# A change to a kernel

A Trainium2 kernel in Tile for eight cores. Each change is traced through the code before it is run; then its result is given, and at the end why.

## The inputs

From the reference program:

~~~python
D_MODEL = 2048
BATCH = 1
SEQ = 256
DEPTH = 1
GRID_W = 64
PLE_DIM = 256
D_ATTN = D_MODEL // 2
D_CONV = D_MODEL - D_ATTN
N_HEADS = 8
HEAD_DIM = D_ATTN // N_HEADS
N_CONV_GROUPS = 8
CONV_W = 3
WIN_ROWS_MAX = 8
WIN_COLS = 16
D_FF = 5632
RMS_EPS = 1e-6
D_IN = 3 * D_ATTN + 3 * D_CONV
kernel_name = 'hybrid_natten_shortconv_macaron_block'
_first_inputs = setup_float32
_narrow_inputs = setup_float32
~~~

The reference program's inputs, by name, type and shape, before any split over the cores:

~~~text
x: bfloat16 [1, 256, 2048]
p: bfloat16 [1, 1, 256, 256]
ffn1_norm: bfloat16 [1, 2048]
ffn1_wg: bfloat16 [1, 2048, 5632]
ffn1_wu: bfloat16 [1, 2048, 5632]
ffn1_wd: bfloat16 [1, 5632, 2048]
mix_norm: bfloat16 [1, 2048]
w_in: bfloat16 [1, 2048, 6144]
rpb: bfloat16 [1, 8, 15, 31]
conv_w: bfloat16 [1, 3, 1024]
conv_b: bfloat16 [1, 1024]
attn_out_norm: bfloat16 [1, 1024]
conv_out_norm: bfloat16 [1, 1024]
w_out: bfloat16 [1, 2048, 2048]
ffn2_norm: bfloat16 [1, 2048]
ffn2_wg: bfloat16 [1, 2048, 5632]
ffn2_wu: bfloat16 [1, 2048, 5632]
ffn2_wd: bfloat16 [1, 5632, 2048]
ple_norm: bfloat16 [1, 2048]
ple_w_gate: bfloat16 [1, 2048, 2048]
ple_w_proj: bfloat16 [1, 256, 2048]
final_norm: bfloat16 [2048]
~~~

## The kernel

This version passes the check below.

~~~python
from concourse import mybir, bass
BF = mybir.dt.bfloat16
F32 = mybir.dt.float32
R8 = ("core_a", "core_b", "hbm")
PR = ("core_a", "core_b")
AF = mybir.ActivationFunctionType
OP = mybir.AluOpType
AX = mybir.AxisListType
def input_shard_spec():
    col = (None, None, R8)
    return {
        "x": col, "ffn1_wg": col, "ffn1_wu": col, "ffn1_wd": col,
        "ffn2_wg": col, "ffn2_wu": col, "ffn2_wd": col,
        "ffn1_norm": (None, R8), "mix_norm": (None, R8), "ffn2_norm": (None, R8),
        "ple_norm": (None, R8), "final_norm": (R8,),
        "w_in": (None, None, "hbm"),
        "rpb": (None, PR, None, None), "conv_w": (None, None, PR), "conv_b": (None, PR),
        "attn_out_norm": (None, PR), "conv_out_norm": (None, PR),
        "w_out": col, "ple_w_gate": col, "ple_w_proj": col,
    }
def kernel(tc, ins, outs):
    nc = tc.nc
    pid = nc.sync.partition_id()
    with (
        tc.tile_pool(name="sb", bufs=1) as sb,
        tc.tile_pool(name="wk", bufs=2) as wk,
        tc.tile_pool(name="ps", bufs=1, space=bass.MemoryType.PSUM) as ps,
        tc.tile_pool(name="pm", bufs=2, space=bass.MemoryType.PSUM) as pm,
        tc.tile_pool(name="dr", bufs=1, space=bass.MemoryType.DRAM) as dr,
    ):
        T = lambda shape, dt, name: sb.tile(shape, dt, name=name, tag=name)
        W = lambda shape, dt, name: wk.tile(shape, dt, name=name, tag=name)
        turn = [0]
        def big(i=None, shape=(128, 512), dt=F32):
            if i is None:
                i = turn[0]
                turn[0] = (i + 1) % 6
            return ps.tile(list(shape), dt, name=f"big{i}", tag=f"big{i}")
        sml = lambda: pm.tile([128, 512], F32, name="sml", tag="sml")
        xall = T([128, 2, 256], BF, "xall")
        nc.sync.dma_start(out=xall[:], in_=ins["x"][0].rearrange("(h t) c -> t h c", t=128))
        prx = T([2, 128], BF, "prx")
        zw = T([128, 512], BF, "zw")
        nc.vector.memset(zw[:], 0.0)
        tb = T([128, 1], F32, "tb")
        nc.vector.memset(tb[:], 0.0)
        def table(f):
            nc.scalar.activation(tb[:], tb[:], f)
        def warm(n, cols=512):
            z = sml()
            for _ in range(n):
                nc.tensor.matmul(z[:, 0:cols], lhsT=zw[:, 0:128], rhs=zw[:, 0:cols], start=True, stop=True)
        prm = T([20, 128], BF, "prm")
        nc.vector.memset(prm[:], 0.0)
        two = lambda a: a.rearrange("(a c) -> a c", c=128)
        nc.scalar.dma_start(out=prx[:], in_=two(ins["ffn1_norm"][0]))
        table(AF.Silu)
        gfin = T([128, 256], BF, "gfin")
        pt = T([128, 2, 256], BF, "pt")
        padr = T([14, 128], BF, "padr")
        nc.vector.memset(padr[:], 0.0)
        onesb = T([128, 1], BF, "onesb")
        nc.vector.memset(onesb[:], 1.0)
        onesf = T([128, 128], F32, "onesf")
        nc.vector.memset(onesf[:], 1.0)
        idf = T([128, 128], F32, "idf")
        nc.gpsimd.memset(idf[:], 1.0)
        nc.gpsimd.affine_select(out=idf[:], in_=idf[:], pattern=[[1, 128]], compare_op=OP.is_equal,
                                fill=0.0, base=0, channel_multiplier=-1)
        idb = T([128, 128], BF, "idb")
        nc.vector.tensor_copy(idb[:], idf[:])
        mhalf = T([128, 2], F32, "mhalf")
        nc.vector.memset(mhalf[:], -0.5)
        mtab = T([128, 8, 2], F32, "mtab")
        nc.vector.memset(mtab[:], 0.0)
        mt4 = mtab[:].rearrange("p (a b) c -> p a (b c)", b=2)
        nc.vector.memset(mt4[:, :, 0:1], 1.0)
        nc.vector.memset(mt4[:, :, 3:4], 1.0)
        mk = T([128, 1, 2], F32, "mk")
        hT = [T([128, 8, 129], F32, f"hT{h}") for h in range(2)]
        hF = T([128, 8, 129], F32, "hF")
        sT = [T([128, 8, 256], BF, f"sT{h}") for h in range(2)]
        gT0 = sT[0][:, :, 0:128]
        gT1 = T([128, 8, 65], F32, "gT1")
        win = T([128, 3, 16, 256], BF, "win")
        hidT = [T([128, 8, 768], BF, f"hidT{h}") for h in range(2)]
        bufs = hT + sT + hidT + [hF, gT1]
        hT = [hT] * 4
        wgu = T([128, 16, 1408], BF, "wgu")
        hid = [T([128, 6, 128], BF, f"hid{h}") for h in range(2)]
        ust = [T([128, 6, 128], BF, f"us{h}") for h in range(2)]
        for h in range(2):
            nc.vector.memset(ust[h][64:128, 5, :], 0.0)
        wo = T([128, 16, 256], BF, "wo")
        wpj = T([128, 2, 256], BF, "wpj")
        kp = lambda a: a.rearrange("(k p) c -> p k c", p=128)
        recent = []
        SYNC = mybir.DependencyInfo(mybir.DependencyClass.Sync, mybir.DependencyReason.DATA)
        def ld(out, in_, cap=8, after=None):
            d = nc.sync.dma_start(out=out, in_=in_)
            if after is not None:
                tc.add_manual_dep(d.ins, after.ins.name, SYNC, reason="load window")
            if len(recent) >= cap:
                tc.add_manual_dep(d.ins, recent[-cap].ins.name, SYNC, reason="loads in flight")
            recent.append(d)
        def load_ffn(i, ks, **kw):
            n = f"ffn{i + 1}_"
            for k in ks:
                ld(wgu[:, k:k + 2, 0:704], kp(ins[n + "wg"][0])[:, k:k + 2, :], **kw)
                kw.pop("after", None)
                ld(wgu[:, k:k + 2, 704:1408], kp(ins[n + "wu"][0])[:, k:k + 2, :], **kw)
        def load_wd(i, t, **kw):
            d = ins[f"ffn{i + 1}_wd"][0]
            for R in range(8):
                r0 = R * 704 + t * 384
                n = (3, 2)[t]
                ld(wds[i][:, R, t * 3:t * 3 + n, :], kp(d[r0:r0 + n * 128, :]), **kw)
                kw.pop("after", None)
            if t:
                ld(wds[i][0:64, :, 5, :], d.rearrange("(r h) c -> h r c", h=704)[640:704], **kw)
        def new_wd(i):
            w = T([128, 8, 6, 256], BF, "wd")
            nc.gpsimd.memset(w[64:128, :, 5, :], 0.0)
            wds.append(w)
        wds = []
        wiv = ins["w_in"][0].rearrange("(k p) (s c) -> p k s c", p=128, s=3)
        def load_in(sec, i, **kw):
            k = i * 4
            ld(win[:, sec, k:k + 4, :], wiv[:, k:k + 4, sec, bass.ds((pid // 2) * 256, 256)], **kw)
        def load_out(**kw):
            for k in range(0, 16, 4):
                ld(wo[:, k:k + 4], kp(ins["w_out"][0])[:, k:k + 4], **kw)
        load_ffn(0, (0,))
        pcx = T([128, 2], F32, "pcx")
        hs = [T([128, 256], F32, f"hs{h}") for h in range(2)]
        with tc.collective(replica_groups=[list(range(8))], shared_outs=[b[:] for b in bufs], sems=24) as cc, tc.manual_schedule():
            free = list(cc.sems)
            def gather(dst, src):
                dst = dst[:] if not isinstance(dst, bass.AP) else dst
                sem = free.pop()
                inc = cc.remote_dma_broadcast_einops(dst, src, remote_sem=sem, repeat="R p f -> S p R f")
                cc.wait_inc(sem, inc, acquire=[dst])
            def send_pl(s, hf, g):
                plf = W([128, 129], F32, "pl")
                pl = plf[:, 0:128].bitcast(BF)
                for j in range(2):
                    nc.vector.tensor_scalar(pl[:, j * 128:(j + 1) * 128], hs[hf][:, j * 128:(j + 1) * 128],
                                            col(g + j), None, OP.mult)
                sq = W([128, 256], BF, "sq")
                nc.scalar.activation(sq[:], hs[hf][:], AF.Square)
                def finish():
                    sp = sml()
                    for j in range(2):
                        nc.tensor.matmul(sp[:, 0:1], lhsT=sq[:, j * 128:(j + 1) * 128], rhs=onesb[:], start=j == 0, stop=j == 1)
                    ev = nc.vector.tensor_copy(plf[:, 128:129], sp[:, 0:1])
                    gather(hT[s][hf], plf[:])
                    return ev
                return finish
            def diag(colt):
                dg = W([128, 128], F32, "dg")
                nc.vector.tensor_scalar(dg[:], idf[:], colt, None, OP.mult)
                return dg
            def bcast(dg, name):
                rp = sml()
                nc.tensor.matmul(rp[:, 0:128], lhsT=onesf[:], rhs=dg[:], start=True, stop=True)
                row = T([128, 128], F32, name)
                nc.vector.tensor_copy(row[:], rp[:, 0:128])
                return row
            def rms_col(s, hf):
                ss = W([128, 1], F32, "ss")
                ev = nc.vector.tensor_reduce(ss[:], hT[s][hf][:, :, 128], axis=AX.X, op=OP.add)
                m = W([128, 1], F32, "m")
                nc.vector.tensor_scalar(m[:], ss[:], 1.0 / 2048, 1e-6, OP.mult, OP.add)
                rc = T([128, 1], F32, f"rc{s % 2}{hf}")
                nc.gpsimd.tensor_tensor(out=rc[:], in0=m[:], in1=mhalf[:, 0:1], op=OP.pow)
                return rc, ev
            def hk(s, hf, k):
                return hT[s][hf][:, k // 2, (k % 2) * 64:(k % 2) * 64 + 64].bitcast(BF)
            ORDER = (0, 1, 2, 5, 6, 7, 8, 3, 4, 9, 10)
            POS = {n: (i // 4 if i < 3 else (i + 1) // 4, i % 4 if i < 3 else (i + 1) % 4) for i, n in enumerate(ORDER)}
            def evict_up(U, row, hd, us, part):
                V = [u[:].rearrange("p (n t) -> p n t", n=4) for u in U]
                rb = lambda P, n: row[P].unsqueeze(1).broadcast_to([P.stop - P.start, n, 128])
                A, L, H = slice(0, 128), slice(0, 64), slice(64, 128)
                gs = W([128, 3, 128], BF, "gs")
                sg = W([128, 3, 128], BF, "sg")
                tt = lambda o, x, y: nc.vector.tensor_tensor(out=o, in0=x, in1=y, op=OP.mult)
                if part == 0:
                    tt(gs[:], V[0][:, 0:3], rb(A, 3))
                    nc.scalar.activation(sg[:], gs[:], AF.Silu)
                    tt(us[L, 0:3], V[1][H, 0:3], rb(H, 3))
                    tt(us[H, 0:3], V[1][L, 1:4], rb(L, 3))
                    return tt(hd[:, 0:3], sg[:], us[:, 0:3])
                tt(gs[:, 0:2], V[2][:, 0:2], rb(A, 2))
                tt(gs[:, 2], V[1][:, 0], row[:])
                nc.scalar.activation(sg[:], gs[:], AF.Silu)
                tt(us[L, 3], V[1][H, 3], row[H])
                tt(us[L, 4:6], V[2][H, 2:4], rb(H, 2))
                tt(us[H, 3:5], V[2][L, 2:4], rb(L, 2))
                return tt(hd[:, 3:6], sg[:], us[:, 3:6])
            def up_k(s, hf, U, k, ns):
                x = hk(s, hf, k)
                for n in ns:
                    b, i = POS[n]
                    nc.tensor.matmul(U[b][:, i * 128:(i + 1) * 128], lhsT=wgu[:, k, n * 128:(n + 1) * 128], rhs=x,
                                     start=k == 0 and i == 0, stop=k == 15, skip_group_check=True)
            G1, G2, G3 = ORDER[:3], ORDER[3:7], ORDER[7:]
            def ups(s, sched, hooks={}, done=None):
                U, rows, dgs = [None, None], [None, None], [None, None]
                for n, step in enumerate(sched):
                    if n in hooks:
                        hooks[n]()
                    hf = step[0]
                    if len(step) == 2:
                        ev = evict_up(U[hf], rows[hf], hid[hf], ust[hf], step[1])
                        if done:
                            done(hf, step[1], ev)
                        continue
                    _, k, ns = step
                    if U[hf] is None:
                        U[hf] = [big(hf * 3 + b) for b in range(3)]
                        rc, _ = rms_col(s, hf)
                        dgs[hf] = diag(rc[:])
                    up_k(s, hf, U[hf], k, ns)
                    if k == 5 and rows[hf] is None:
                        rows[hf] = bcast(dgs[hf], f"row{hf}")
            warm(14, 128)
            sxs = []
            for hf in range(2):
                junk = W([128, 256], BF, "junk")
                sx = W([128, 1], F32, "sx")
                nc.scalar.activation(junk[:], xall[:, hf], AF.Square, accum_out=sx[:])
                sxs.append(sx)
            for hf in range(2):
                tp = pm.tile([128, 1024], BF, name="sml", tag="sml")
                plf = W([128, 129], F32, "pl")
                pl = plf[:, 0:128].bitcast(BF)
                for j in range(2):
                    nc.tensor.transpose(tp[:, j * 128:(j + 1) * 128], xall[:, hf, j * 128:(j + 1) * 128], idb[:])
                if hf == 0:
                    tx = big(0, (128, 1024), BF)
                    nc.tensor.transpose(tx[:, 0:2], prx[:], idb[0:2, 0:2])
                    nc.vector.tensor_copy(pcx[:], tx[:, 0:2])
                for j in range(2):
                    nc.vector.tensor_scalar(pl[:, j * 128:(j + 1) * 128], tp[:, j * 128:(j + 1) * 128], pcx[:, j:j + 1], None, OP.mult)
                last = nc.vector.tensor_copy(plf[:, 128:129], sxs[hf][:])
                nc.scalar.activation(hs[hf][:], tp[:, 0:256], AF.Copy)
                gather(hT[0][hf], plf[:])
            warm(40, 128)
            load_ffn(0, (2,), after=last)
            smalls = [
                (padr[0:7, 48:79], ins["rpb"][0, 0, 4:11, :]),
                (padr[7:14, 48:79], ins["rpb"][0, 1, 4:11, :]),
                (prm[2:4, :], two(ins["mix_norm"][0])),
                (prm[4:6, :], two(ins["ffn2_norm"][0])),
                (prm[6:8, :], two(ins["ple_norm"][0])),
                (prm[8:14, :], ins["conv_w"][0].rearrange("w (g c) -> (w g) c", c=128)),
                (prm[14:16, :], two(ins["conv_b"][0])),
                (prm[16:18, :], two(ins["attn_out_norm"][0])),
                (prm[18:20, :], two(ins["conv_out_norm"][0])),
                (mk[:], mtab[:, bass.ds(pid, 1), :]),
            ]
            skew = dr.tile([14, 64, 128], BF, name="skew")
            sk = skew[:].rearrange("(h k) a b -> h k (a b)", h=2)[:, :, 63:63 + 64 * 127].rearrange("h k (c w) -> h c k w", w=127)
            biasb = T([128, 2, 2, 4, 64], BF, "biasb")
            for k in range(4, 16, 2):
                load_ffn(0, (k,))
                for o_, i_ in smalls[:2]:
                    nc.sync.dma_start(out=o_, in_=i_)
                smalls = smalls[2:]
                if k == 8:
                    nc.sync.dma_start(out=skew[:], in_=padr[:].unsqueeze(1).broadcast_to([14, 64, 128]))
            new_wd(0)
            load_wd(0, 0)
            for r in range(4):
                for h in range(2):
                    nc.sync.dma_start(out=biasb[(r % 2) * 64:(r % 2) * 64 + 64, r // 2, h, :, :], in_=sk[h, :, 3 - r:7 - r, 0:64])
            load_wd(0, 1)
            winq = [(sec, i) for sec in (1, 2, 0) for i in range(4)]
            def next_in(n, after=None):
                for _ in range(n):
                    sec, i = winq.pop(0)
                    load_in(sec, i, after=after)
                    after = None
            pcol = T([128, 20], F32, "pcol")
            col = lambda i: pcol[:, i:i + 1]
            wsel = T([128, 2], F32, "wsel")
            bias = T([128, 2, 2, 4, 64], F32, "bias")
            cdg = T([128, 6, 128], BF, "cdg")
            ptT = T([128, 2, 256], BF, "ptT")
            pp = [T([128, 256], F32, f"pp{h}") for h in range(2)]
            def params():
                t0 = pm.tile([128, 1024], BF, name="sml", tag="sml")
                nc.tensor.transpose(t0[:, 0:20], prm[:], idb[0:20, 0:20])
                nc.vector.tensor_copy(pcol[:], t0[:, 0:20])
                wa = W([128, 2], F32, "wa")
                nc.vector.tensor_scalar(wa[:], pcol[:, 16:18], mk[:, 0, 0:1], None, OP.mult)
                nc.vector.scalar_tensor_tensor(out=wsel[:], in0=pcol[:, 18:20], scalar=mk[:, 0, 1:2], in1=wa[:],
                                               op0=OP.mult, op1=OP.add)
                for j in range(6):
                    nc.vector.tensor_scalar(cdg[:, j], idb[:], col(8 + j), None, OP.mult)
            def masks():
                nc.vector.tensor_scalar(bias[:], biasb[:], 128.0 ** 0.5, None, OP.mult)
                for b in range(2):
                    P = slice(b * 64, b * 64 + 64)
                    lo = bias[P].rearrange("p f h k w -> p (f h k) w")
                    nc.gpsimd.affine_select(out=lo[:, :, 0:48], in_=lo[:, :, 0:48], pattern=[[0, 16], [1, 48]],
                                            compare_op=OP.is_ge, fill=-1e30, base=8, channel_multiplier=-1)
                    nc.gpsimd.affine_select(out=lo[:, :, 16:64], in_=lo[:, :, 16:64], pattern=[[0, 16], [-1, 48]],
                                            compare_op=OP.is_ge, fill=-1e30, base=7 - 16, channel_multiplier=1)
            def down2(i, hf, hooks={}):
                O = big(hf * 3)
                w = wds[i]
                n = 0
                for part in range(2):
                    for R in range(8):
                        for t in range(part * 3, part * 3 + 3):
                            if n in hooks:
                                hooks[n]()
                            for j in range(2):
                                nc.tensor.matmul(O[:, j * 128:(j + 1) * 128], lhsT=w[:, R, t, j * 128:(j + 1) * 128],
                                                 rhs=hidT[hf][:, R, t * 128:(t + 1) * 128], start=n == 0 and j == 0,
                                                 stop=n == 47, skip_group_check=True)
                            n += 1
                nc.vector.scalar_tensor_tensor(out=hs[hf][:], in0=O[:, 0:256], scalar=0.5, in1=hs[hf][:], op0=OP.mult, op1=OP.add)
                fin[hf] = send_pl(2 * i + 1, hf, (2, 6)[i])
            def hid_send(i):
                def send(hf, part, ev):
                    c = slice(part * 384, part * 384 + 384)
                    gather(hidT[hf][:, :, c], hid[hf][:, part * 3:part * 3 + 3, :].rearrange("p t c -> p (t c)"))
                    if (i, hf, part) in sent:
                        sent[i, hf, part](ev)
                return send
            sent = {}
            fin = [None, None]
            def ple_proj():
                for hf in range(2):
                    tp = pm.tile([128, 1024], BF, name="sml", tag="sml")
                    for kk in range(2):
                        nc.tensor.transpose(tp[:, kk * 128:(kk + 1) * 128], pt[:, hf, kk * 128:(kk + 1) * 128], idb[:])
                    nc.vector.tensor_copy(ptT[:, :, hf * 128:(hf + 1) * 128], tp[:, 0:256].rearrange("p (a t) -> p a t", a=2))
                for hf in range(2):
                    q_ = sml()
                    for kk in range(2):
                        nc.tensor.matmul(q_[:, 0:256], lhsT=ptT[:, kk, hf * 128:(hf + 1) * 128], rhs=wpj[:, kk, :], start=kk == 0, stop=kk == 1)
                    nc.scalar.activation(pp[hf][:], q_[:, 0:256], AF.Copy, scale=0.5)
            sched = [(0, 0, ORDER), (0, 1, ORDER)]
            for k in range(9):
                sched += [(1, k, ORDER)] + ([(0, k + 2, ORDER)] if k + 2 < 9 else [])
            sched += [(0, k, ORDER) for k in range(9, 16)] + [(0, 0), (0, 1)]
            sched += [(1, k, G1 + G2) for k in range(9, 16)] + [(1, 0)]
            sched += [(1, k, G3) for k in range(9, 16)] + [(1, 1)]
            sent[0, 1, 0] = lambda ev: next_in(3, ev)
            sent[0, 1, 1] = lambda ev: next_in(3, ev)
            ups(0, sched, {24: params}, done=hid_send(0))
            table(AF.Exp)
            masks()
            down2(0, 0)
            down2(0, 1, {10: lambda: next_in(6, fin[0]())})
            s = 1
            X = [T([128, 2, 256], BF, f"X{i}") for i in range(3)]
            vv = [T([128, 2, 128], BF, f"vv{h}") for h in range(2)]
            gc = T([128, 2, 258], BF, "gc")
            nc.vector.memset(gc[:, :, 0:1], 0.0)
            nc.vector.memset(gc[:, :, 257:258], 0.0)
            PO = {}
            rcs, rws, dgs = [None, None], [None, None], [None, None]
            v2 = lambda t: t[:, 0:256].rearrange("p (j t) -> p j t", j=2)
            hcol = lambda hf: slice(hf * 128, hf * 128 + 128)
            def proj(hf, sec, mid={}):
                PO[hf, sec] = big()
                O = v2(PO[hf, sec])
                for k in range(16):
                    if k in mid:
                        mid[k]()
                    for j in range(2):
                        nc.tensor.matmul(O[:, j], lhsT=win[:, sec, k, j * 128:(j + 1) * 128], rhs=hk(s, hf, k),
                                         start=k == 0 and j == 0, stop=k == 15, skip_group_check=True)
            def evp(hf, sec):
                nc.vector.tensor_tensor(out=X[sec][:, :, hcol(hf)], in0=v2(PO[hf, sec]),
                                        in1=rws[hf][:].unsqueeze(1).broadcast_to([128, 2, 128]), op=OP.mult)
            def v_tok(hf):
                tp = pm.tile([128, 1024], BF, name="sml", tag="sml")
                for j in range(2):
                    nc.tensor.transpose(tp[:, j * 128:(j + 1) * 128], X[2][:, j, hcol(hf)], idb[:])
                nc.scalar.activation(vv[hf][:], v2(tp), AF.Copy)
            def gate_c(hf):
                o = 1 + hf * 128
                nc.vector.tensor_tensor(out=gc[:, :, o:o + 128], in0=X[1][:, :, hcol(hf)], in1=X[2][:, :, hcol(hf)], op=OP.mult)
            A_ = [dict() for _ in range(2)]
            def scores(hf):
                S = big()
                sc = W([128, 2, 256], F32, "sc")
                mx = W([128, 2], F32, "mx")
                pe = W([128, 2, 256], BF, "pe")
                sm = W([128, 2], F32, "sm")
                for j in range(2):
                    Sj = S[:, j * 256:(j + 1) * 256]
                    nc.tensor.matmul(Sj, lhsT=X[0][:, j, hcol(hf)], rhs=X[1][:, j, :], start=j == 0, stop=True, skip_group_check=True)
                for j in range(2):
                    Sj = S[:, j * 256:(j + 1) * 256]
                    nc.vector.tensor_tensor_reduce(out=sc[:, j], in0=Sj, in1=bias[:, hf, j].rearrange("p k w -> p (k w)"),
                                                   scale=-(128.0 ** -0.5), scalar=3e38, op0=OP.add, op1=OP.min, accum_out=mx[:, j:j + 1])
                    nc.scalar.activation(pe[:, j], sc[:, j], AF.Exp, bias=mx[:, j:j + 1], scale=-1.0, accum_out=sm[:, j:j + 1])
                A_[hf].update(pe=pe, sm=sm)
            def probs_t(hf):
                pe = A_[hf]["pe"]
                tp = pm.tile([128, 1024], BF, name="sml", tag="sml")
                for j in range(2):
                    for kk in range(2):
                        nc.tensor.transpose(tp[:, (j * 2 + kk) * 128:(j * 2 + kk + 1) * 128], pe[:, j, kk * 128:(kk + 1) * 128], idb[:])
                pT = W([128, 512], BF, "pT")
                nc.vector.tensor_copy(pT[:], tp[:, 0:512])
                s2 = W([128, 2], F32, "s2")
                sm = A_[hf]["sm"]
                nc.vector.scalar_tensor_tensor(out=s2[:], in0=sm[:], scalar=1e-6, in1=sm[:], op0=OP.mult, op1=OP.mult)
                A_[hf].update(pT=pT, s2=s2)
            def pv(hf):
                O = big()
                for j in range(2):
                    for kk in range(2):
                        nc.tensor.matmul(O[:, j * 128:(j + 1) * 128], lhsT=A_[hf]["pT"][:, (j * 2 + kk) * 128:(j * 2 + kk + 1) * 128],
                                         rhs=vv[kk][:, j], start=j == 0 and kk == 0, stop=kk == 1, skip_group_check=True)
                oj = W([128, 2, 128], BF, "oj")
                so = W([128, 2], F32, "so")
                for j in range(2):
                    nc.scalar.activation(oj[:, j], O[:, j * 128:(j + 1) * 128], AF.Square, accum_out=so[:, j:j + 1])
                A_[hf].update(so=so, O=O)
            def pv_norm(hf):
                s3 = W([128, 2], F32, "s3")
                nc.vector.scalar_tensor_tensor(out=s3[:], in0=A_[hf]["so"][:], scalar=1.0 / 128, in1=A_[hf]["s2"][:], op0=OP.mult, op1=OP.add)
                ro = W([128, 2], F32, "ro")
                nc.gpsimd.tensor_tensor(out=ro[:], in0=s3[:], in1=mhalf[:], op=OP.pow)
                A_[hf].update(ro=ro)
            def attn_norm(hf):
                ao = W([128, 2, 128], BF, "ao")
                for j in range(2):
                    nc.vector.tensor_scalar(ao[:, j], A_[hf]["O"][:, j * 128:(j + 1) * 128], A_[hf]["ro"][:, j:j + 1], mk[:, 0, 0:1],
                                            OP.mult, OP.mult)
                A_[hf].update(ao=ao)
            def conv_mm(hf):
                o = hf * 128
                P = big()
                for g in range(2):
                    for j in range(3):
                        nc.tensor.matmul(P[:, g * 128:(g + 1) * 128], lhsT=cdg[:, j * 2 + g], rhs=gc[:, g, o + j:o + j + 128],
                                         start=g == 0 and j == 0, stop=j == 2, skip_group_check=True)
                A_[hf].update(P=P)
            def conv_gate(hf):
                y = T([128, 2, 128], F32, f"y{hf}")
                for g in range(2):
                    nc.vector.scalar_tensor_tensor(out=y[:, g], in0=A_[hf]["P"][:, g * 128:(g + 1) * 128], scalar=col(14 + g),
                                                   in1=X[0][:, g, hcol(hf)], op0=OP.add, op1=OP.mult)
                ysq = W([128, 2, 128], BF, "ysq")
                nc.scalar.activation(ysq[:], y[:], AF.Square)
                A_[hf].update(y=y, ysq=ysq)
            def conv_norm(hf):
                sp = sml()
                for g in range(2):
                    nc.tensor.matmul(sp[:, g:g + 1], lhsT=A_[hf]["ysq"][:, g], rhs=onesb[:], start=g == 0, stop=True, skip_group_check=True)
                m = W([128, 2], F32, "mc")
                nc.vector.tensor_scalar(m[:], sp[:, 0:2], 1.0 / 128, 1e-6, OP.mult, OP.add)
                rc = W([128, 2], F32, "rcc")
                nc.gpsimd.tensor_tensor(out=rc[:], in0=m[:], in1=mhalf[:], op=OP.pow)
                A_[hf].update(rcc=rc)
            def conv_diag(hf):
                dg = W([128, 2, 128], F32, "dgc")
                for g in range(2):
                    nc.vector.tensor_scalar(dg[:, g], idf[:], A_[hf]["rcc"][:, g:g + 1], mk[:, 0, 1:2], OP.mult, OP.mult)
                A_[hf].update(dg=dg)
            def conv_out(hf):
                rp = sml()
                nc.tensor.matmul(rp[:, 0:256], lhsT=onesf[:], rhs=A_[hf]["dg"][:].rearrange("p g t -> p (g t)"), start=True, stop=True)
                ct = W([128, 2, 128], BF, "ct")
                nc.vector.tensor_tensor(out=ct[:], in0=A_[hf]["y"][:], in1=v2(rp), op=OP.mult)
                A_[hf].update(ct=ct)
            def mix_send(hf):
                tq = sml()
                nc.tensor.matmul(tq[:, 0:256], lhsT=idb[:], rhs=A_[hf]["ct"][:].rearrange("p g t -> p (g t)"), start=True, stop=False,
                                 skip_group_check=True)
                for j in range(2):
                    nc.tensor.matmul(tq[:, j * 128:(j + 1) * 128], lhsT=A_[hf]["ao"][:, j], rhs=idb[:], start=False, stop=True,
                                     skip_group_check=True)
                at = W([128, 2, 128], BF, "at")
                ev = nc.vector.tensor_tensor(out=at[:], in0=v2(tq), in1=wsel[:].unsqueeze(2).broadcast_to([128, 2, 128]), op=OP.mult)
                gather(sT[hf], at[:].rearrange("p j t -> p (j t)"))
                return ev
            def start_half(hf):
                rcs[hf], ev = rms_col(s, hf)
                dgs[hf] = diag(rcs[hf][:])
                return ev
            def row_of(hf):
                rws[hf] = bcast(dgs[hf], f"row{hf}")
            O2 = [None, None]
            def wout(hf):
                O2[hf] = big()
                n = 0
                for R in range(8):
                    for i in range(2):
                        kb = R + i if R % 2 == 0 else 7 + R + i
                        for j in range(2):
                            nc.tensor.matmul(O2[hf][:, j * 128:(j + 1) * 128], lhsT=wo[:, kb, j * 128:(j + 1) * 128],
                                             rhs=sT[hf][:, R, i * 128:(i + 1) * 128], start=n == 0,
                                             stop=n >= 30, skip_group_check=True)
                            n += 1
            def res2(hf):
                nc.vector.tensor_tensor(out=hs[hf][:], in0=hs[hf][:], in1=O2[hf][:, 0:256], op=OP.add)
                fin[hf] = send_pl(2, hf, 4)
            def late():
                ev = fin[1]()
                load_out(after=ev)
                load_ffn(1, (0, 2))
            start_half(0)
            proj(0, 1, {6: late, 10: lambda: row_of(0)})
            evp(0, 1)
            proj(0, 2)
            evp(0, 2)
            proj(0, 0, {8: lambda: v_tok(0)})
            gate_c(0)
            evp(0, 0)
            start_half(1)
            proj(1, 1, {8: lambda: row_of(1)})
            evp(1, 1)
            proj(1, 2, {6: lambda: scores(0)})
            evp(1, 2)
            gate_c(1)
            def mid_a():
                conv_mm(0)
                probs_t(0)
                conv_gate(0)
            def mid_b():
                pv(0)
                pv_norm(0)
                conv_norm(0)
            proj(1, 0, {5: lambda: v_tok(1), 7: mid_a, 13: mid_b})
            evp(1, 0)
            attn_norm(0)
            conv_mm(1)
            scores(1)
            conv_diag(0)
            conv_out(0)
            conv_gate(1)
            ev = mix_send(0)
            load_ffn(1, (4, 6), after=ev)
            probs_t(1)
            conv_norm(1)
            pv(1)
            conv_diag(1)
            pv_norm(1)
            conv_out(1)
            attn_norm(1)
            ev = mix_send(1)
            load_ffn(1, (8,), after=ev)
            table(AF.Silu)
            lates = [
                (gfin[:], ins["final_norm"][:].partition_broadcast(128)),
                (pt[:], ins["p"][0, 0].rearrange("(h t) c -> t h c", t=128)),
                (wpj[:], kp(ins["ple_w_proj"][0])),
            ]
            new_wd(1)
            wout(0)
            res2(0)
            warm(8, 128)
            fin[0]()
            wout(1)
            res2(1)
            warm(8, 128)
            ev = fin[1]()
            load_ffn(1, range(10, 16, 2), after=ev)
            load_wd(1, 0, cap=4)
            load_wd(1, 1, cap=4)
            for o_, i_ in lates:
                ld(o_, i_, cap=4)
            wgt = T([128, 16, 256], BF, "wo")
            def load_gate(ev):
                for k in range(0, 16, 8):
                    ld(wgt[:, k:k + 8], kp(ins["ple_w_gate"][0])[:, k:k + 8], after=ev)
            sent[1, 1, 1] = load_gate
            lag = 5
            sched = [(0, k, ORDER) for k in range(lag)]
            for k in range(16):
                sched += [(1, k, G2)] + ([(0, k + lag, ORDER)] if k + lag < 16 else [])
                if k + lag == 15:
                    sched += [(0, 0), (0, 1)]
            sched += [(1, k, G1) for k in range(16)] + [(1, 0)]
            sched += [(1, k, G3) for k in range(16)] + [(1, 1)]
            ups(2, sched, done=hid_send(1))
            down2(1, 0)
            down2(1, 1, {10: lambda: fin[0](), 12: ple_proj})
            G, H, rh = [None, None], [None, None], [None, None]
            def gate_scale(hf):
                rc, _ = rms_col(3, hf)
                rh[hf] = T([128, 1], F32, f"rh{hf}")
                nc.vector.tensor_scalar(rh[hf][:], rc[:], 0.5, None, OP.mult)
            def gate_mm(hf, ks):
                if ks[0] == 0:
                    G[hf] = [big(0 if hf == 0 else 2), None]
                for k in ks:
                    nc.tensor.matmul(G[0][0][:, 0:256], lhsT=hk(3, 0, k), rhs=wgt[:, k, :], start=k == 0, stop=k == 15)
            def gate_mm_b(j):
                G[1][j] = big(3 + j)
                for k in range(16):
                    nc.tensor.matmul(G[1][j][:, 0:128], lhsT=hk(3, 1, k), rhs=wgt[:, k, j * 128:(j + 1) * 128], start=k == 0, stop=k == 15)
            def h_tok(hf):
                H[hf] = big(1 if hf == 0 else 2)
                for j in range(2):
                    nc.tensor.transpose(H[hf][:, j * 128:(j + 1) * 128], hs[hf][:, j * 128:(j + 1) * 128], idf[:])
            def gate_ev(hf, src, c0, n, pl, acc):
                c = slice(c0, c0 + n)
                g = T([128, n], F32, f"g{hf}{c0}")
                nc.scalar.activation(g[:], src, AF.Tanh, scale=rh[hf][:, 0:1])
                nc.vector.scalar_tensor_tensor(out=g[:], in0=g[:], scalar=1.0, in1=pp[hf][:, c], op0=OP.add, op1=OP.mult)
                h4 = T([128, n], F32, f"h4{hf}{c0}")
                nc.vector.tensor_tensor(out=h4[:], in0=g[:], in1=H[hf][:, c], op=OP.add)
                junk = W([128, 256], BF, "junk")
                nc.scalar.activation(junk[:, 0:n], h4[:], AF.Square, accum_out=acc)
                nc.vector.tensor_tensor(out=pl, in0=h4[:], in1=gfin[:, c], op=OP.mult)
            def store(ot, hf, q_):
                nc.sync.dma_start(out=outs[0][0][hf * 128:(hf + 1) * 128, q_ * 1024:(q_ + 1) * 1024],
                                  in_=ot[:, q_ * 4:q_ * 4 + 4].rearrange("p r c -> p (r c)"))
            h_tok(0)
            gate_scale(0)
            gate_mm(0, range(0, 10))
            fin[1]()
            gate_mm(0, range(10, 16))
            plA = W([128, 129], F32, "pl")
            gate_ev(0, G[0][0][:, 0:256], 0, 256, plA[:, 0:128].bitcast(BF), plA[:, 128:129])
            gather(hF, plA[:])
            h_tok(1)
            warm(16, 256)
            gate_scale(1)
            G[1] = [None, None]
            sqc = T([128, 1], F32, "sqc")
            plB0 = T([128, 128], BF, "plB0")
            plB1 = T([128, 65], F32, "plB1")
            gate_mm_b(0)
            gate_mm_b(1)
            gate_ev(1, G[1][0][:, 0:128], 0, 128, plB0[:], sqc[:])
            gather(gT0, plB0[:])
            gate_ev(1, G[1][1][:, 0:128], 128, 128, plB1[:, 0:64].bitcast(BF), plB1[:, 64:65])
            nc.vector.tensor_tensor(out=plB1[:, 64:65], in0=plB1[:, 64:65], in1=sqc[:], op=OP.add)
            gather(gT1, plB1[:])
            def final_col(ss_src):
                ss = W([128, 1], F32, "ss")
                nc.vector.tensor_reduce(ss[:], ss_src, axis=AX.X, op=OP.add)
                m = W([128, 1], F32, "m")
                nc.vector.tensor_scalar(m[:], ss[:], 1.0 / 2048, 1e-6, OP.mult, OP.add)
                rc = W([128, 1], F32, "rcf")
                nc.gpsimd.tensor_tensor(out=rc[:], in0=m[:], in1=mhalf[:, 0:1], op=OP.pow)
                return rc
            rc = final_col(hF[:, :, 128])
            ots = T([128, 3, 16, 256], BF, "win")
            ot = ots[:, 0, 0:8, :]
            src = hF[:, :, 0:128].bitcast(BF)
            nc.vector.tensor_scalar(ot[:, 0:4], src[:, 0:4], rc[:, 0:1], None, OP.mult)
            store(ot, 0, 0)
            nc.vector.tensor_scalar(ot[:, 4:8], src[:, 4:8], rc[:, 0:1], None, OP.mult)
            store(ot, 0, 1)
            rc = final_col(gT1[:, :, 64])
            ot = ots[:, 1, 0:8, :]
            s0, s1 = gT0, gT1[:, :, 0:64].bitcast(BF)
            nc.scalar.activation(ot[:, 4:8, 128:256], s1[:, 4:8], AF.Copy, scale=rc[:, 0:1])
            nc.vector.tensor_scalar(ot[:, 0:4, 0:128], s0[:, 0:4], rc[:, 0:1], None, OP.mult)
            nc.vector.tensor_scalar(ot[:, 0:4, 128:256], s1[:, 0:4], rc[:, 0:1], None, OP.mult)
            store(ot, 1, 0)
            nc.vector.tensor_scalar(ot[:, 4:8, 0:128], s0[:, 4:8], rc[:, 0:1], None, OP.mult)
            store(ot, 1, 1)
~~~

## The check

Each version is built for the chip and then run in the instruction-level simulator with its race detector on. The run must end, and the outputs must be finite and agree with the reference within bounds. A version can fail by a data race, a semaphore race, a deadlock, NaN or inf, wrong values, a read of memory that it has not written, or a refusal by the build. The simulator fills memory that was never written with NaN and refuses most reads of bytes that still belong to an earlier tile. Tile gives a tile its slot at its first write; tiles of one tag take their slots in the order in which the code first writes them, while other ready work may be reordered; a deadlock over slots is found when the kernel is built.

## Change 1, to the kernel above

~~~diff
--- before.py
+++ after.py
@@ -268,14 +268,14 @@
                 for o_, i_ in smalls[:2]:
                     nc.sync.dma_start(out=o_, in_=i_)
                 smalls = smalls[2:]
-                if k == 8:
-                    nc.sync.dma_start(out=skew[:], in_=padr[:].unsqueeze(1).broadcast_to([14, 64, 128]))
             new_wd(0)
             load_wd(0, 0)
-            for r in range(4):
-                for h in range(2):
-                    nc.sync.dma_start(out=biasb[(r % 2) * 64:(r % 2) * 64 + 64, r // 2, h, :, :], in_=sk[h, :, 3 - r:7 - r, 0:64])
             load_wd(0, 1)
+            def load_bias(ev):
+                ld(skew[:], padr[:].unsqueeze(1).broadcast_to([14, 64, 128]), after=ev)
+                for r in range(4):
+                    for h in range(2):
+                        nc.sync.dma_start(out=biasb[(r % 2) * 64:(r % 2) * 64 + 64, r // 2, h, :, :], in_=sk[h, :, 3 - r:7 - r, 0:64])
             winq = [(sec, i) for sec in (1, 2, 0) for i in range(4)]
             def next_in(n, after=None):
                 for _ in range(n):
@@ -287,6 +287,8 @@
             wsel = T([128, 2], F32, "wsel")
             bias = T([128, 2, 2, 4, 64], F32, "bias")
             cdg = T([128, 6, 128], BF, "cdg")
+            idA = T([128, 128], BF, "idA")
+            idC = T([128, 128], BF, "idC")
             ptT = T([128, 2, 256], BF, "ptT")
             pp = [T([128, 256], F32, f"pp{h}") for h in range(2)]
             def params():
@@ -297,6 +299,8 @@
                 nc.vector.tensor_scalar(wa[:], pcol[:, 16:18], mk[:, 0, 0:1], None, OP.mult)
                 nc.vector.scalar_tensor_tensor(out=wsel[:], in0=pcol[:, 18:20], scalar=mk[:, 0, 1:2], in1=wa[:],
                                                op0=OP.mult, op1=OP.add)
+                nc.vector.tensor_scalar(idA[:], idb[:], mk[:, 0, 0:1], None, OP.mult)
+                nc.vector.tensor_scalar(idC[:], idb[:], mk[:, 0, 1:2], None, OP.mult)
                 for j in range(6):
                     nc.vector.tensor_scalar(cdg[:, j], idb[:], col(8 + j), None, OP.mult)
             def masks():
@@ -350,13 +354,13 @@
             sched += [(0, k, ORDER) for k in range(9, 16)] + [(0, 0), (0, 1)]
             sched += [(1, k, G1 + G2) for k in range(9, 16)] + [(1, 0)]
             sched += [(1, k, G3) for k in range(9, 16)] + [(1, 1)]
-            sent[0, 1, 0] = lambda ev: next_in(3, ev)
+            sent[0, 1, 0] = load_bias
             sent[0, 1, 1] = lambda ev: next_in(3, ev)
             ups(0, sched, {24: params}, done=hid_send(0))
             table(AF.Exp)
             masks()
             down2(0, 0)
-            down2(0, 1, {10: lambda: next_in(6, fin[0]())})
+            down2(0, 1, {10: lambda: next_in(9, fin[0]())})
             s = 1
             X = [T([128, 2, 256], BF, f"X{i}") for i in range(3)]
             vv = [T([128, 2, 128], BF, f"vv{h}") for h in range(2)]
@@ -380,9 +384,10 @@
                 nc.vector.tensor_tensor(out=X[sec][:, :, hcol(hf)], in0=v2(PO[hf, sec]),
                                         in1=rws[hf][:].unsqueeze(1).broadcast_to([128, 2, 128]), op=OP.mult)
             def v_tok(hf):
-                tp = pm.tile([128, 1024], BF, name="sml", tag="sml")
-                for j in range(2):
-                    nc.tensor.transpose(tp[:, j * 128:(j + 1) * 128], X[2][:, j, hcol(hf)], idb[:])
+                tp = sml()
+                for j in range(2):
+                    nc.tensor.matmul(tp[:, j * 128:(j + 1) * 128], lhsT=X[2][:, j, hcol(hf)], rhs=idA[:], start=j == 0, stop=True,
+                                     skip_group_check=True)
                 nc.scalar.activation(vv[hf][:], v2(tp), AF.Copy)
             def gate_c(hf):
                 o = 1 + hf * 128
@@ -432,12 +437,6 @@
                 ro = W([128, 2], F32, "ro")
                 nc.gpsimd.tensor_tensor(out=ro[:], in0=s3[:], in1=mhalf[:], op=OP.pow)
                 A_[hf].update(ro=ro)
-            def attn_norm(hf):
-                ao = W([128, 2, 128], BF, "ao")
-                for j in range(2):
-                    nc.vector.tensor_scalar(ao[:, j], A_[hf]["O"][:, j * 128:(j + 1) * 128], A_[hf]["ro"][:, j:j + 1], mk[:, 0, 0:1],
-                                            OP.mult, OP.mult)
-                A_[hf].update(ao=ao)
             def conv_mm(hf):
                 o = hf * 128
                 P = big()
@@ -447,7 +446,7 @@
                                          start=g == 0 and j == 0, stop=j == 2, skip_group_check=True)
                 A_[hf].update(P=P)
             def conv_gate(hf):
-                y = T([128, 2, 128], F32, f"y{hf}")
+                y = W([128, 2, 128], BF, "y")
                 for g in range(2):
                     nc.vector.scalar_tensor_tensor(out=y[:, g], in0=A_[hf]["P"][:, g * 128:(g + 1) * 128], scalar=col(14 + g),
                                                    in1=X[0][:, g, hcol(hf)], op0=OP.add, op1=OP.mult)
@@ -457,29 +456,30 @@
             def conv_norm(hf):
                 sp = sml()
                 for g in range(2):
-                    nc.tensor.matmul(sp[:, g:g + 1], lhsT=A_[hf]["ysq"][:, g], rhs=onesb[:], start=g == 0, stop=True, skip_group_check=True)
+                    nc.tensor.matmul(sp[:, 256 + g:257 + g], lhsT=A_[hf]["ysq"][:, g], rhs=onesb[:], start=g == 0, stop=True, skip_group_check=True)
+                for g in range(2):
+                    nc.tensor.matmul(sp[:, g * 128:(g + 1) * 128], lhsT=A_[hf]["y"][:, g], rhs=idC[:], start=False, stop=True,
+                                     skip_group_check=True)
                 m = W([128, 2], F32, "mc")
-                nc.vector.tensor_scalar(m[:], sp[:, 0:2], 1.0 / 128, 1e-6, OP.mult, OP.add)
+                nc.vector.tensor_scalar(m[:], sp[:, 256:258], 1.0 / 128, 1e-6, OP.mult, OP.add)
                 rc = W([128, 2], F32, "rcc")
                 nc.gpsimd.tensor_tensor(out=rc[:], in0=m[:], in1=mhalf[:], op=OP.pow)
-                A_[hf].update(rcc=rc)
-            def conv_diag(hf):
-                dg = W([128, 2, 128], F32, "dgc")
+                A_[hf].update(rcc=rc, sp=sp)
+            def conv_scale(hf):
+                ct = W([128, 2, 128], BF, "ct")
                 for g in range(2):
-                    nc.vector.tensor_scalar(dg[:, g], idf[:], A_[hf]["rcc"][:, g:g + 1], mk[:, 0, 1:2], OP.mult, OP.mult)
-                A_[hf].update(dg=dg)
-            def conv_out(hf):
-                rp = sml()
-                nc.tensor.matmul(rp[:, 0:256], lhsT=onesf[:], rhs=A_[hf]["dg"][:].rearrange("p g t -> p (g t)"), start=True, stop=True)
-                ct = W([128, 2, 128], BF, "ct")
-                nc.vector.tensor_tensor(out=ct[:], in0=A_[hf]["y"][:], in1=v2(rp), op=OP.mult)
+                    nc.scalar.activation(ct[:, g], A_[hf]["sp"][:, g * 128:(g + 1) * 128], AF.Copy, scale=A_[hf]["rcc"][:, g:g + 1])
                 A_[hf].update(ct=ct)
+            def mix_join(hf):
+                ao = W([128, 2, 128], BF, "ao")
+                for j in range(2):
+                    nc.vector.scalar_tensor_tensor(out=ao[:, j], in0=A_[hf]["O"][:, j * 128:(j + 1) * 128], scalar=A_[hf]["ro"][:, j:j + 1],
+                                                   in1=A_[hf]["ct"][:, j], op0=OP.mult, op1=OP.add)
+                A_[hf].update(ao=ao)
             def mix_send(hf):
                 tq = sml()
-                nc.tensor.matmul(tq[:, 0:256], lhsT=idb[:], rhs=A_[hf]["ct"][:].rearrange("p g t -> p (g t)"), start=True, stop=False,
-                                 skip_group_check=True)
-                for j in range(2):
-                    nc.tensor.matmul(tq[:, j * 128:(j + 1) * 128], lhsT=A_[hf]["ao"][:, j], rhs=idb[:], start=False, stop=True,
+                for j in range(2):
+                    nc.tensor.matmul(tq[:, j * 128:(j + 1) * 128], lhsT=A_[hf]["ao"][:, j], rhs=idb[:], start=j == 0, stop=True,
                                      skip_group_check=True)
                 at = W([128, 2, 128], BF, "at")
                 ev = nc.vector.tensor_tensor(out=at[:], in0=v2(tq), in1=wsel[:].unsqueeze(2).broadcast_to([128, 2, 128]), op=OP.mult)
@@ -509,46 +509,44 @@
             def late():
                 ev = fin[1]()
                 load_out(after=ev)
-                load_ffn(1, (0, 2))
+                load_ffn(1, (0, 2, 4))
             start_half(0)
             proj(0, 1, {6: late, 10: lambda: row_of(0)})
             evp(0, 1)
             proj(0, 2)
             evp(0, 2)
-            proj(0, 0, {8: lambda: v_tok(0)})
+            start_half(1)
             gate_c(0)
+            proj(1, 1, {0: lambda: v_tok(0), 8: lambda: row_of(1)})
+            evp(1, 1)
+            proj(0, 0)
             evp(0, 0)
-            start_half(1)
-            proj(1, 1, {8: lambda: row_of(1)})
-            evp(1, 1)
             proj(1, 2, {6: lambda: scores(0)})
             evp(1, 2)
             gate_c(1)
             def mid_a():
+                probs_t(0)
                 conv_mm(0)
-                probs_t(0)
                 conv_gate(0)
             def mid_b():
                 pv(0)
                 pv_norm(0)
                 conv_norm(0)
-            proj(1, 0, {5: lambda: v_tok(1), 7: mid_a, 13: mid_b})
+            proj(1, 0, {3: lambda: v_tok(1), 5: mid_a, 12: mid_b})
             evp(1, 0)
-            attn_norm(0)
             conv_mm(1)
             scores(1)
-            conv_diag(0)
-            conv_out(0)
+            conv_scale(0)
             conv_gate(1)
+            mix_join(0)
             ev = mix_send(0)
-            load_ffn(1, (4, 6), after=ev)
+            load_ffn(1, (6,), after=ev)
             probs_t(1)
             conv_norm(1)
             pv(1)
-            conv_diag(1)
             pv_norm(1)
-            conv_out(1)
-            attn_norm(1)
+            conv_scale(1)
+            mix_join(1)
             ev = mix_send(1)
             load_ffn(1, (8,), after=ev)
             table(AF.Silu)
~~~

### Trace

1. Hunks in order.
 - The `skew` write and the eight `biasb` reads move into `load_bias(ev)`. This touches DRAM tile `skew`, `padr`, `biasb` and list `recent`.
 - `idA`, `idC` are new [128,128] bf16 tiles, filled in `params` from `idb` and `mk`.
 - `sent[0,1,0]` becomes `load_bias`, and the last `next_in` goes from 6 to 9.
 - `v_tok` becomes a masked matmul into an fp32 `sml`.
 - `attn_norm` goes. `y` becomes bf16 in pool `wk`.
 - `conv_norm` uses columns 256:258 for sums and 0:256 for the transposed `y`.
 - `conv_diag`/`conv_out` become `conv_scale`; `mix_join` is new; `mix_send` loses a matmul.
 - `late` loads ffn2 chunks (0,2,4). The half order changes, so the `big` rotation changes.

2. Bias loading. Who writes `biasb` before `masks()` reads it? `ups(0, ...)` calls `done(hf, part, ev)`, hence `sent[0,1,0](ev)` at step `(1,0)`, before `masks()` in program order. `padr` comes from the first `smalls` pair at k=4. The flat slice ends at 63+8128=8191 of 8192. For r=0..3, partitions (r%2)*64 and index r//2 cover all four blocks, h covers both heads. The DMA guide in the Trainium skill says a DMA reading an earlier DMA's bytes needs that DMA's completion wait, the queue being no substitute; `skew` is a Tile DRAM tile, so the read after write gets a semaphore. That path is ordered.

3. Could the sync queue now block for ever? `skew` waits on `ev`, the last multiply of `evict_up` part 0, already ahead on VectorE, and on `recent[-8]`, an earlier wd load. Neither depends on anything behind it. `masks()` stalls VectorE and GpSimd until `biasb` lands, but every gather of stage 0 was written before. No cycle.

4. Counts of loads. `winq` holds 12 entries: 3 at `(1,1)` and 9 in `down2(0,1)` hook 10, so 12 in all, sections 1, 2, 0, before any `proj`. ffn2 chunks: (0,2,4), (6,), (8,), then 10, 12, 14: eight pairs, none missing. `wgu` has finished its stage 0 readers, and Tile tracks those.

5. `idA`/`idC`. `params` runs at hook 24; `mk` is the tenth `smalls` entry, loaded in the fifth trip (two per trip, six trips). Even cores get mk=(1,0), odd cores (0,1), since `mt4` sets elements 0 and 3 of each pair. Written before `v_tok` and `conv_norm` read them.

6. `v_tok`: `lhsT=X[2][:, j, hcol]` is [channel, token], `rhs=idA`, giving [token, channel] times the mask. Does `start=j == 0` spoil j=1? The PSUM page of the Trainium skill says the first flag clears bits over the whole bank and quadrants, and a later unflagged write overwrites where the bit is clear. j=0 finished its columns already, j=1 overwrites 128:256. Both operands bf16, output fp32: legal.

7. `conv_norm`: the g=0 sum with start=True at column 256 clears the bank; column 257 then overwrites; columns 0:128 and 128:256 with start=False also find clear bits. Stale bits from the earlier tile in that slot are gone, because the clear covers all four quadrants (128 output rows). No start follows. The VectorE read of 256:258 is written after all four matmuls, and Tile serialises engines on one bank.

8. Zeros. On odd cores `vv` is 0, so `O` and `so` are 0, and s3 = 1e-6·sm². The maximum score contributes exp(0)=1, so sm≥1 and ro≤1000: product 0, no NaN. On even cores `y·0` is 0 and rcc is finite because of the 1e-6. So `ct` or `O*ro` is exactly zero on the wrong side, and `mix_join` adds the correct term. Layouts: `ro` and `rcc` are per token, `O` and `sp` are [token, channel]. `mix_send` transposes `ao` back to [channel, token], where `wsel` is per channel. Values agree; the new roundings (`y` to bf16) are of the same size as those already on `ct` and `ao`.

9. Legality. `mix_join` has one PSUM input (`O`), with `ct` and `ro` in SBUF. `conv_scale` reads PSUM on ScalarE with a [128,1] scale. GpSimd still gets SBUF only. SBUF: two 256-byte tiles added, `y0`, `y1` and `dgc` removed; usage falls.

10. `big` by hand: (0,1)→0, (0,2)→1, (1,1)→2, (0,0)→3, (1,2)→4, scores(0)→5, (1,0)→0, conv_mm(0)→1, pv(0)→2, conv_mm(1)→3, scores(1)→4, pv(1)→5, wout→0, 1. Each earlier holder has its `evp` or reader written before the reuse: `evp(0,2)` before 1, `evp(1,1)` before 2, `evp(0,0)` before 3, `evp(1,2)` before 4, scores(0) reads before 5. `O` of half 0 in slot 2 is next replaced only in `ups(2)`. Does `sp` held until `conv_scale` starve `sml` (two slots)? Between `conv_norm(0)` and `conv_scale(0)` only `big` tiles are taken; the same for half 1. No slot cycle.

11. Operands against the new order. `v_tok(0)` at k=0 of `proj(1,1)` follows `evp(0,2)`. `scores(0)` needs `X[1]` for both halves: `evp(1,1)` precedes, and `X[0]` half 0 from `evp(0,0)` precedes. `conv_mm(0)` reads `gc` columns 0..129, column 129 being half 1: `gate_c(1)` precedes `proj(1,0)`. `pv(0)` at k=12 needs `vv[1]`, made at k=3. `conv_gate(1)` follows `evp(1,0)`. `start_half(1)` follows `late`, which issues the gather it waits for, on every core.

12. Remote overwrite of `hT[0]`: `proj(0,0)` now reads it later. A stage 2 broadcast from a peer needs that peer's `wout(0)`, which needs this core's `mix_send(0)`; its matmuls sit after `proj(0,0)` on TensorE, whose matmuls the skill's TensorE page says complete in program order. `hT[1]` is likewise guarded by `mix_send(1)`. Gather count and semaphore order are unchanged.

13. Weighing: no fault stands. The riskiest new access is the unflagged write of `sp[:, 0:256]`, closed by the `start=g == 0` matmul at column 256 clearing the bank. Next is the late `skew`/`biasb` chain, closed by Tile's tracking and by `masks()` coming later. The forecast is a pass, with a small remainder for rounding bounds.

Verdict before the run: it passes the check (chance of passing: 88 in 100).

### Result

The version passed the check.

## Why change 1 passed

A near version read memory that it had not written, or went out of bounds:

~~~text
concourse.bass_interp.WorkerFailure: Worker process crashed during simulation: 1 (exit code 1), 2 (exit code 1), 3 (exit code 1), 4 (exit code 1), 5 (exit code 1), 6 (exit code 1), 7 (exit code 1), 8 (exit code 1)
Worker 1 raised RuntimeError: Attempt to read data for sbuf tensor win_147 (id: 27) accessed memory that's uninitialized
(The other workers' errors are in this exception's `raised`, and on stderr.)
~~~

From that version to this one:

~~~diff
--- before.py
+++ after.py
@@ -361,5 +361,5 @@
             masks()
             down2(0, 0)
-            down2(0, 1, {10: lambda: next_in(6, fin[0]())})
+            down2(0, 1, {10: lambda: next_in(9, fin[0]())})
             s = 1
             X = [T([128, 2, 256], BF, f"X{i}") for i in range(3)]
~~~

The easiest break is the load count of `win`. `winq` holds 12 chunks (three sections of four), and `next_in(n)` pops exactly n. Giving `sent[0, 1, 0]` to `load_bias` removes one call of three, so what remains must still total 12. The line `down2(0, 1, {10: lambda: next_in(9, fin[0]())})`, with the 3 left in `sent[0, 1, 1]`, does that.

The near version kept `next_in(6, fin[0]())`: 3 + 6 = 9. In the order `(1, 2, 0)`, all of sections 1 and 2 and chunk `(0, 0)` were loaded. Chunks `(0, 1)`, `(0, 2)` and `(0, 3)`, which are `win[:, 0, 4:16]`, had no writer. Its run stopped at "sbuf tensor win_147 ... uninitialized". The first such read is likely `proj(0, 0)` at k=4; the message names the tensor, not the instruction. The one line that differs is this count.

The deciding rule, that a plain matmul's read of never-written SBUF bytes is refused, comes from the check and the message; the count comes from the code. Nothing else fills `win` before the projections. In the kernel before the change, 3 + 3 + 6 = 12 protected the same reads.

The new unflagged `sp` writes also hold: the `start=g == 0` matmul at column 256 clears the bank's bits (PSUM page).

The trace in hindsight. Step 4 decided it: "3 at `(1,1)` and 9 in `down2(0,1)` hook 10, so 12 in all", recounted as 12 of 12, is exactly what the near version lacked. Step 13 ranked the `sp` write and the bias chain as riskier and left this count out.

Step 9's space list leaves out the new `y` tag. With it, 1536 bytes are added (512 for `idA` and `idC`, 1024 for `y`) and 4096 removed, so usage still falls.

The result settles for the simulator the doubts over bf16 rounding, the masked sums and the `sml` slots. How the chip behaves is not run. No step rested on left-out lines.

To carry over. When a change takes over one call site that drains a shared load queue, add up what the remaining calls pop and compare it with the queue's length before the first reader.
